# A change to a kernel

A Trainium2 kernel in raw Bass. Each change is traced through the code before it is run; then its result is given, and at the end why.

## The inputs

From the reference program:

~~~python
D_MODEL = 2048
BATCH = 1
SEQ = 256
DEPTH = 1
DEC_BATCH = 8
DEC_SEQ = 16
PAST_LEN = 256
CHUNK = 64
SWA_WIDTH = D_MODEL // 2
GLA_WIDTH = D_MODEL - SWA_WIDTH
SWA_HEAD_DIM = 64
SWA_HEADS = SWA_WIDTH // SWA_HEAD_DIM
SWA_KV_HEADS = max(1, SWA_HEADS // 8)
SWA_GROUP = SWA_HEADS // SWA_KV_HEADS
WINDOW = 128
WINDOW_CHUNKS = WINDOW // CHUNK
BAND = (WINDOW_CHUNKS + 1) * CHUNK
GLA_HEADS = 4
GLA_DV = GLA_WIDTH // GLA_HEADS
GLA_DK = GLA_DV // 2
GLA_GATE_RANK = 16
GLA_GATE_NORM = 16.0
GLA_BLOCK = 16
N_GROUPS = 4
EXPERTS_PER_GROUP = 8
N_EXPERTS = N_GROUPS * EXPERTS_PER_GROUP
TOP_K = 2
EXPERT_HIDDEN = D_MODEL // 4
MOE_BLOCK = 128
N_MOD = 6
EPS = 1e-6
NEG_INF = -1e30
IN_SIZES = (SWA_HEADS * SWA_HEAD_DIM, SWA_KV_HEADS * SWA_HEAD_DIM, SWA_KV_HEADS * SWA_HEAD_DIM,
            GLA_HEADS * GLA_DK, GLA_HEADS * GLA_DK, GLA_HEADS * GLA_DV, GLA_HEADS * GLA_DV,
            GLA_GATE_RANK)
D_IN = sum(IN_SIZES)
~~~

The reference program's inputs, by name, type and shape:

~~~text
x_prompt: float32 [1, 256, 2048]
x_sample: float32 [8, 16, 2048]
cache_swa_k: float32 [1, 8, 128, 2, 64]
cache_swa_v: float32 [1, 8, 128, 2, 64]
state_gla: float32 [1, 8, 4, 128, 256]
c_prompt: float32 [1, 2048]
c_sample: float32 [8, 2048]
g_mix_norm: float32 [1, 2048]
g_ffn_norm: float32 [1, 2048]
w_ada: float32 [1, 2048, 12288]
b_ada: float32 [1, 12288]
w_in: float32 [1, 2048, 4368]
attn_sinks: float32 [1, 16]
w_gla_gate: float32 [1, 16, 512]
b_gla_gate: float32 [1, 512]
g_gla_norm: float32 [1, 256]
w_out: float32 [1, 2048, 2048]
w_router_group: float32 [1, 2048, 4]
b_router_group: float32 [1, 4]
w_router_expert: float32 [1, 2048, 32]
b_router_expert: float32 [1, 32]
w_expert_gate: float32 [1, 32, 2048, 512]
w_expert_up: float32 [1, 32, 2048, 512]
w_expert_down: float32 [1, 32, 512, 2048]
g_final: float32 [2048]
~~~

## The kernel

This version passes the check below. Parts that the changes do not touch are left out, as marked.

~~~python
from contextlib import ExitStack
import concourse.bass as bass
from concourse import mybir
from concourse.alu_op_type import AluOpType as ALU
ACT = mybir.ActivationFunctionType
AX = mybir.AxisListType
F32 = mybir.dt.float32
I32 = mybir.dt.int32
U32 = mybir.dt.uint32
P = 128
D = 2048
KC = D // P
NT = 3
TOK = NT * P
NMOD = 6
DEC_B, DEC_T = 8, 16
# ... lines 17 to 23 left out
QN = 512
EPS = 1e-6
BIG = 4096.0
NEG = -1e30
# ... lines 28 to 39 stand in the diff
    if not isinstance(n, int) or n > 0:
        eng.wait_ge(sem, n)
# ... lines 42 to 51 left out
class Chain:
    def __init__(self, eng, sem):
        self.eng, self.sem, self.n, self.extra, self.at = eng, sem, 0, 0, 0
    def __call__(self, ins):
        ins.then_inc(self.sem, 1)
        self.n += 1
        self.eng.wait_ge(self.sem, self.extra + self.n)
    def count(self, ins):
        ins.then_inc(self.sem, 1)
        self.n += 1
    def wait(self):
        self.eng.wait_ge(self.sem, self.extra + self.n)
    def loop_from_one(self, per):
        self.n -= per
    def enter(self, i, per):
        self.at, self.per, self.extra = self.n, per, i * per
    def leave(self, times):
        assert self.n - self.at == self.per, (self.n - self.at, self.per)
        self.n, self.extra = self.at + times * self.per, 0
def encoder_step(nc, A, O):
    with ExitStack() as ctx:
        def sb(name, shape, dt=F32):
            return ctx.enter_context(nc.sbuf_tensor(name, shape, dt))
        def sem(name):
            return ctx.enter_context(nc.semaphore(name))
        ring = sb("ring", [P, RING * D])
        xbuf = sb("xbuf", [P, NT * D])
        hbuf = sb("hbuf", [P, KC * TOK])
        zbuf = sb("zbuf", [P, 16 * TOK])
        dbuf = sb("dbuf", [P, 2 * D])
        kva = sb("kva", [P, NT, 256])
        modr = sb("modr", [P, NMOD, QN])
        low = sb("low", [P, 1024])
        abT = low[:, 0:TOK]
# ... lines 86 to 89 left out
        ident = sb("ident", [P, P])
# ... lines 91 to 111 left out
        bank = [ctx.enter_context(nc.psum_tensor(f"bank{i}", [P, QN], F32)) for i in range(8)]
# ... lines 113 to 115 left out
        def unit(s):
            return ring[:, s * D:(s + 1) * D]
        def unit_pair(s):
            return ring[:, s * D:(s + 2) * D]
        arena = ring[:, PRE * D:RING * D]
        x = xbuf[:, :].rearrange("p (t d) -> p t d", t=NT)
        vr = xbuf[:, :].rearrange("p (a t c) -> p a t c", a=2, t=NT)
        hT = hbuf[:, :].rearrange("p (k n) -> p k n", k=KC)
# ... lines 124 to 131 stand in the diff
        empty = arena[:, 7200:7297].bitcast(I32)
        tri_le = arena[:, 6144:6272]
        after = arena[:, 6272:6400]
        tri_gts = arena[:, 6400:6528]
# ... lines 136 to 146 left out
        PT = dbuf[:, 3072:4096].rearrange("p (u n) -> p u n", u=2)
# ... lines 148 to 155 left out
        qdm = arena[:, 2048:3072].rearrange("p (u h n) -> p u h n", u=2, h=GH)
        kks = [arena[:, 3072:3584], kk]
        levels = modr[:, 0, :]
        until, causal = modr[:, 1, 0:128], modr[:, 1, 128:256]
# ... lines 160 to 166 stand in the diff
        br = kflat[:, 576:612]
        tab_a = hbuf[:, 5120:5152].bitcast(I32)
        tab_f = hbuf[:, 5152:5248].rearrange("p (q e) -> p q e", q=3)
        gbc = dbuf[:, :].rearrange("p (q c) -> p q c", q=2)
        mul_tmp = zbuf[:, 0:1536].rearrange("p (u c) -> p u c", u=NT)
# ... lines 172 to 182 left out
        gfin = hbuf[:, 2048:4096]
# ... lines 184 to 191 stand in the diff
        mods, modT_ps, modT_sb = sem("mods"), sem("modT_ps"), sem("modT_sb")
        h_prompt, h_sample = sem("h_prompt"), sem("h_sample")
        ev_a, ev_v = sem("ev_a"), sem("ev_v")
# ... lines 195 to 203 left out
        s_st = [sem("s_st0"), sem("s_st1")]
        kv_ps, s_new, inter, sp_out = sem("kv_ps"), sem("s_new"), sem("inter"), sem("sp_out")
        osq, r_exp, og_sb, ogT_ps, ogT_sb = sem("osq"), sem("r_exp"), sem("og_sb"), sem("ogT_ps"), sem("ogT_sb")
        gbc_ps, gbc_sb = sem("gbc_ps"), sem("gbc_sb")
        x_in2, x1, x1sq, x1sum = sem("x_in2"), sem("x1"), sem("x1sq"), sem("x1sum")
# ... lines 209 to 227 left out
        ada_v = w_ada.rearrange("(k p) (m c) -> p k m c", p=P, m=NMOD)
        in_v = w_in.rearrange("(k p) c -> p k c", p=P)
        out_v = w_out.rearrange("(k p) c -> p k c", p=P)
# ... lines 231 to 246 left out
        def o_bank(t, h):
# ... lines 248 to 312 stand in the diff
                    sp.dma_start(unit_pair(j), half_v.rearrange("p e f -> p (e f)")).then_inc(loaded[j], 16)
            expert(0, True)
            with sp.Fori(1, NE) as e:
                expert(e, False)
            sp.wait_ge(ov_rdy, 1)
            n_over = sp.value_load(ov_i[0:1, 0:1], min_val=0, max_val=NOVER)
            with sp.If(n_over > 0):
                with sp.Fori(0, n_over) as i:
                    e = sp.value_load(ov_i[0:1, bass.ds(i + 1, 1)], min_val=0, max_val=NE - 1)
                    for j in range(0, UE, 2):
                        sp.wait_ge(unit_used, U_MOE + UE * (NE - 1) + UE * i + j + 2)
# ... lines 324 to 328 left out
        def _(pool):
# ... lines 330 to 378 left out
            g.iota(token[:, :, :], [[TOK, 2], [P, NT]], base=0, channel_multiplier=1, allow_small_or_imprecise_dtypes=True)
            link(g.iota(tok_i[:, :], [[TOK, 2], [P, NT]], base=0, channel_multiplier=1))
            link(g.memset(half[0:64, :], 0.0))
            link(g.memset(half[64:128, :], 1.0))
# ... lines 383 to 395 stand in the diff
            g.dma_start(wgate[16:17, :], A["b_gla_gate"]).then_inc(small_in, 16)
            g.dma_start(gheadb[:, :], A["g_gla_norm"].broadcast_to([P, DV])).then_inc(small_in, 16)
            g.dma_start(sinkb[:, :], A["attn_sinks"].broadcast_to([P, SWA_H])).then_inc(small_in, 16)
            sk = A["attn_sinks"].rearrange("a (j h u) -> u h a j", j=SWA_KV, u=2)
            for u in range(2):
                for h in range(4):
                    r = 64 * u + 16 * h
                    g.dma_start(sinks_s[r:r + 16, :], sk[u, h].broadcast_to([16, SWA_KV]),
                                allow_slow_non_contiguous=True).then_inc(small_in, 16)
# ... lines 405 to 410 left out
            def pairs(m, w):
# ... lines 412 to 418 left out
                link(g.affine_select(out=right, in_=right, compare_op=ALU.is_ge, fill=0.0, base=w,
# ... lines 420 to 426 stand in the diff
            for m, value in ((until, 1.0 / 16.0), (causal, 1.0)):
# ... lines 428 to 433 left out
            pool.wait_ge(ev_a, 1)
            pool.wait_ge(ev_v, 1)
            for name, c in (("swa_k", 0), ("swa_v", 128)):
# ... lines 437 to 443 stand in the diff
            g.dma_start(wr[:, :, GRP:], A["w_router_expert"][0].rearrange("(k p) c -> p k c", p=P)).then_inc(router_in, 16)
            g.dma_start(br[:, 0:GRP], A["b_router_group"].broadcast_to([P, GRP])).then_inc(router_in, 16)
# ... lines 446 to 452 stand in the diff
            pool.wait_ge(s_new, 2)
            g.dma_start(O["gla_state_prompt"][0, 0].rearrange("h k v -> k h v"),
                        state.rearrange("p (h v) -> p h v", h=GH)).then_inc(sp_out, 16)
            for u in range(2):
                pool.wait_ge(s_new, 2 * u + 4)
                for q in range(4):
                    g.dma_start(so_v[2 * q + u], Sin[u][:, q, :].rearrange("p (h v) -> p h v", h=GH)).then_inc(s_st[u], 16)
            pool.wait_ge(og_sb, NT)
            for t in range(2):
                g.dma_start(x[:, t, :], A["x_prompt"][0, t * P:(t + 1) * P, :]).then_inc(x_in2, 16)
# ... lines 463 to 541 left out
        def _(pe):
            mm, tr = nc.tensor.matmul, nc.tensor.transpose
            pe.wait_ge(ident_ready, 1)
            pe.wait_ge(c_in, 32)
            for k in range(KC):
# ... lines 547 to 640 stand in the diff
            for q in range(4):
# ... lines 642 to 704 left out
            for s in range(24 + 3):
                if s < 24:
                    scores(s)
                if 0 <= s - 2 < 24:
# ... lines 709 to 716 stand in the diff
            pe.wait_ge(small_in, 16 * 15)
            pe.wait_ge(o_sb, 24)
            def gate_logits(t):
                mm(bank[5 + t][:, :], abT[:, t * P:(t + 1) * P], wgate, start=True, stop=True).then_inc(lg_ps, 1)
# ... lines 721 to 798 left out
            def mixed_T(t):
                pe.wait_ge(og_sb, t + 1)
                for c in range(8):
# ... lines 802 to 808 stand in the diff
            decays(0)
# ... lines 810 to 830 left out
            def spread(m, banks, before):
                for kind in range(2):
                    for q in range(4):
                        if kind:
                            pe.wait_ge(gbc_sb, before + q + 1)
                        r = slice(32 * q, 32 * q + 32)
# ... lines 837 to 860 stand in the diff
                if n == 1:
                    pe.wait_ge(x1, 5)
# ... lines 863 to 867 left out
                mm(bank[b + 1][:, :], sel[r, n // 4, :], modr[r, 3, :], start=True, stop=True).then_inc(bc_ps, 1)
# ... lines 869 to 905 left out
            pe.wait_ge(gbc_sb, 16)
            def rows_T(u, e, gat_need):
                pe.wait_ge(gat[u], gat_need)
                rows = xg[u].rearrange("p (n c) -> p c n", c=8)
                for c in range(8):
                    last = tr(bank[c // 4][:, (c % 4) * P:(c % 4 + 1) * P], rows[:, c, :], ident[:, :])
# ... lines 912 to 918 stand in the diff
                for j in range(8):
                    expert_landed(j, e)
                    w = unit(j).rearrange("p (k f) -> p k f", k=4)
# ... lines 922 to 927 left out
                    last.then_inc(unit_used, 1)
# ... lines 929 to 966 left out
        def _(act):
# ... lines 968 to 970 left out
            def inv_rms(sq, n_done, cols, out, n):
                act.wait_ge(sq, n_done)
                af(rs[:, 0, out], stat[:, cols], ACT.Ln, scale=1.0 / n, bias=stat[:, 45:46]).then_inc(rlog, 1)
# ... lines 974 to 977 left out
            rcount = [0]
# ... lines 979 to 985 stand in the diff
                    act.wait_ge(xsq, t)
                af(hbuf[:, 0:D], x[:, t, :], ACT.Square, accum_out=stat[:, t:t + 1]).then_inc(xsq, 1)
            inv_rms(xsq, 3, slice(0, NT), slice(0, NT), D)
# ... lines 989 to 1008 stand in the diff
                    act.wait_ge(silu_sb, 1)
                af(r_tmp[t % 2], vr[:, 1, t, :], ACT.Exp, scale=-1.0).then_inc(r_exp, 1)
            for i in range(4):
                act.wait_ge(unit_used, U_V + 4 * i + 4)
                for c in range(2):
                    o = 1024 * c + QN * (i % 2)
# ... lines 1015 to 1023 stand in the diff
            act.wait_ge(kT_ps, 1)
# ... lines 1025 to 1027 left out
            for s in range(24 + 3):
# ... lines 1029 to 1036 left out
                if 0 <= s - 2 < 24:
# ... lines 1038 to 1041 left out
                    src, dst = bank[4 + r % 2], PT[:, r % 2, :]
# ... lines 1043 to 1050 left out
                if 0 <= s - 3 < 24:
                    r = s - 3
                    act.wait_ge(o_ps, r + 1)
                    src = bank[6][:, 0:P]
# ... lines 1055 to 1186 left out
        def _(dve):
            link = Chain(dve, ch_v)
            v = nc.vector
            ts, tt, stt, cp = v.tensor_scalar, v.tensor_tensor, v.scalar_tensor_tensor, v.tensor_copy
# ... lines 1191 to 1193 left out
            def refine(done, cols, out, n):
                y, m, w = (rs[:, q, out] for q in range(3))
                dve.wait_ge(rstd, done)
                link_(ts(m, stat[:, cols], 1.0 / n, EPS, ALU.mult, ALU.add))
                link_(tt(w, y, y, ALU.mult))
                link_(tt(w, w, m, ALU.mult))
# ... lines 1200 to 1248 stand in the diff
                s_ = r_tmp[t % 2]
                link(ts(s_, s_, 1.0, None, ALU.add))
# ... lines 1251 to 1253 left out
                tt(r4, r4, gheadb[:, :].unsqueeze(1).broadcast_to([P, GH, DV]), ALU.mult).then_inc(silu_sb, 1)
            for i in range(4):
                dve.wait_ge(unit_used, U_V + 4 * i + 4)
# ... lines 1257 to 1264 stand in the diff
                    for t in range(NT):
                        silu_gain(t)
            dve.wait_ge(ev_a, 1)
# ... lines 1268 to 1274 stand in the diff
            dve.wait_ge(kT_ps, 1)
            for j in range(SWA_KV):
                last = cp(kT2[:, j, :], bank[j][:, 0:TOK])
# ... lines 1278 to 1280 left out
            dve.wait_ge(small_in, 16 * 15)
# ... lines 1282 to 1305 left out
            def soft_b(s):
# ... lines 1307 to 1311 left out
                for u in range(2):
# ... lines 1313 to 1329 stand in the diff
                stt(lg[:, t, :], bank[5 + t][:, :], 0.0, lg[:, t, :], ALU.min, ALU.subtract).then_inc(lg_sb, 1)
            def decayed(t):
                q3, k3 = zT[:, 8:12, t * P:(t + 1) * P], zT[:, 12:16, t * P:(t + 1) * P]
# ... lines 1333 to 1419 left out
            dve.wait_ge(s_in[1], 64)
# ... lines 1421 to 1443 stand in the diff
            for s, (n, t, q) in enumerate(H2_STEPS):
# ... lines 1445 to 1567 left out
                    y_copy(0, i + NE, 16 * 16 + 16 * i)
# ... lines 1569 to 1575 stand in the diff
                if t < 2:
                    dve.nop().then_inc(fin_rs, 1)
                    return
                stt(x[:, t, :], x[:, t, :], rs[:, 0, t:t + 1], gfin, ALU.mult, ALU.mult).then_inc(fin_rdy, 1)
# ... lines 1580 to 1612 left out
~~~

## The check

Each version is built for the chip and then run in the instruction-level simulator with its race detector on. The run must end, and the outputs must be finite and agree with the reference within bounds. A version can fail by a data race, a semaphore race, a deadlock, NaN or inf, wrong values, a read of memory that it has not written, or a refusal by the build. The simulator fills memory that was never written with NaN and refuses most reads of bytes that still belong to an earlier tile.

## Change 1, to the kernel above

~~~diff
--- before.py
+++ after.py
@@ -28,12 +28,10 @@
 COL_KV, COL_QB, COL_VB, COL_AB = 1024, 1280, 2304, 4352
 PRE = 8
 RING = 12
-U_ADA0 = 0
-U_KVA = 2 * KC
-U_T = U_KVA + 3
-U_V = U_T + 48
-U_ADA4 = U_V + 16
-U_OUT = U_ADA4 + 32
+U_AB = 8
+U_T = U_AB + 1
+U_V = U_T + 12
+U_OUT = U_V + 16
 U_MOE = U_OUT + 16
 UE = 12
 def wait_count(eng, sem, n):
@@ -124,8 +122,9 @@
         zT = zbuf[:, :].rearrange("p (k n) -> p k n", k=16)
         crow = zbuf[0:9, 0:D]
         ctmp = dbuf[:, 2560:2704].rearrange("p (k r) -> p k r", k=KC)
-        bias = arena[:, 0:2048].rearrange("p (m c) -> p m c", m=4)
-        mix_gain = arena[:, 3072:3584]
+        brow = zbuf[0:48, 2048:2176]
+        bcol = arena[:, 7600:7648]
+        pick = arena[:, 7648:7657]
         ffn_gain = arena[:, 5120:5632]
         modT = arena[:, 7300:7588].rearrange("p (m k r) -> p m k r", m=2, k=KC)
         cT = dbuf[:, 2048:2560].rearrange("p (k r) -> p k r", k=KC)
@@ -160,7 +159,7 @@
         state = zbuf[:, 0:1024]
         pre = zbuf[:, 1024:1536].rearrange("p (h n) -> p h n", h=GH)
         Sin = [dbuf[:, :].rearrange("p (q c) -> p q c", q=4),
-               ring[:, D:3 * D].rearrange("p (q c) -> p q c", q=4)]
+               ring[:, 5 * D:7 * D].rearrange("p (q c) -> p q c", q=4)]
         r_tmp = [arena[:, 1024 * u:1024 * u + 1024] for u in range(2)]
         kflat = kva[:, :, :].rearrange("p t c -> p (t c)")
         wr = kflat[:, 0:576].rearrange("p (k c) -> p k c", k=KC)
@@ -184,8 +183,11 @@
         yk = [ring[:, 4096 * t:4096 * t + 4096].rearrange("p (k d) -> p k d", k=2) for t in range(NT)]
         sqf = ring[:, 12288:14336]
         loaded = [sem(f"loaded{s}") for s in range(RING)]
-        unit_used = sem("unit_used")
-        x_in, c_in, small_in, cache_in, bias_in = (sem(n) for n in ("x_in", "c_in", "small_in", "cache_in", "bias_in"))
+        unit_used, ada_used = sem("unit_used"), sem("ada_used")
+        x_in = [sem("x_in0"), sem("x_in1"), sem("x_in_s")]
+        c_in, small_in, cache_in, bias_in = (sem(n) for n in ("c_in", "small_in", "cache_in", "bias_in"))
+        pick_sb, mod_t = sem("pick_sb"), sem("mod_t")
+        brow_in, brow_ps, bcol_sb, part_sb, ab_sb = (sem(n) for n in ("brow_in", "brow_ps", "bcol_sb", "part_sb", "ab_sb"))
         ident_ready, gate_zero, consts = sem("ident_ready"), sem("gate_zero"), sem("consts")
         c_exp, cT_ps, cT_sb = sem("c_exp"), sem("cT_ps"), sem("cT_sb")
         xsq, xn, xT_ps, xT_sb = sem("xsq"), sem("xn"), sem("xT_ps"), sem("xT_sb")
@@ -248,65 +250,77 @@
             if t == 2:
                 return bank[GO_BANKS[h]][:, 0:DV]
             return bank[5 + h // 2][:, (h % 2) * DV:(h % 2 + 1) * DV]
-        def loads_before(s):
-            return len(range(s, U_MOE, PRE)) if s < PRE else 0
+        loads = [0] * RING
+        landing = {}
+        def w_slot(n):
+            return n % 4
+        def a_slot(n):
+            return 4 + n % 4
         block = ctx.enter_context(nc.Block())
         @block.sync
         def _(sp):
             sp.dma_start(crow[0:1, :], A["c_prompt"]).then_inc(c_in, 16)
             sp.dma_start(crow[1:9, :], A["c_sample"]).then_inc(c_in, 16)
             for t in range(2):
-                sp.dma_start(x[:, t, :], A["x_prompt"][0, t * P:(t + 1) * P, :]).then_inc(x_in, 16)
-            sp.dma_start(x[:, 2, :], A["x_sample"].rearrange("b t d -> (b t) d")).then_inc(x_in, 16)
-            def fetch(n, src, dst=None, shift=0):
-                if n >= PRE:
-                    sp.wait_ge(unit_used, n - PRE + 1 + shift)
-                dst = unit(n % PRE) if dst is None else dst
-                sp.dma_start(dst, src).then_inc(loaded[n % PRE], 16)
+                sp.dma_start(x[:, t, :], A["x_prompt"][0, t * P:(t + 1) * P, :]).then_inc(x_in[t], 16)
+            sp.dma_start(x[:, 2, :], A["x_sample"].rearrange("b t d -> (b t) d")).then_inc(x_in[2], 16)
+            sp.dma_start(brow[0:32, :], A["b_ada"][0, 0:2 * D].rearrange("(k c) -> k c", c=P)).then_inc(brow_in, 16)
+            sp.dma_start(brow[32:48, :], A["g_mix_norm"][0].rearrange("(k c) -> k c", c=P)).then_inc(brow_in, 16)
             def quad(s):
                 return unit(s).rearrange("p (k c) -> p k c", k=4)
-            for m in range(2):
-                for k in range(KC):
-                    fetch(U_ADA0 + m * KC + k, ada_v[:, k, m, :])
-            for q in range(2):
-                n = U_KVA + q
-                fetch(n, in_v[:, 8 * q:8 * q + 8, COL_KV:COL_KV + 256],
-                      unit(n % PRE).rearrange("p (k c) -> p k c", k=8))
-            n = U_KVA + 2
-            fetch(n, in_v[:, :, COL_AB:COL_AB + 16], unit(n % PRE)[:, 0:256].rearrange("p (k c) -> p k c", k=KC))
-            with sp.Fori(0, 2) as a:
-                n = U_T
-                for b in range(2):
-                    for q in range(4):
-                        fetch(n, in_v[:, 4 * q:4 * q + 4, bass.ds(a * COL_QB + QN * b, QN)], quad(n % PRE), 24 * a)
-                        n += 1
-                    for k in range(8 * b, 8 * b + 8):
-                        fetch(n, ada_v[:, k, bass.ds(a + 2, 1), :].rearrange("p m c -> p (m c)"), None, 24 * a)
-                        n += 1
-            for i in range(4):
-                for q in range(4):
-                    n = U_V + 4 * i + q
-                    c = COL_VB + QN * ((i + 2) % 4)
-                    fetch(n, in_v[:, 4 * q:4 * q + 4, c:c + QN], quad(n % PRE))
-            for m in range(2):
-                for k in range(KC):
-                    fetch(U_ADA4 + m * KC + k, ada_v[:, k, 4 + m, :])
-            for i in range(4):
-                for q in range(4):
-                    n = U_OUT + 4 * i + q
-                    if n == U_OUT + 6:
-                        sp.wait_ge(s_st[1], 64)
-                    fetch(n, out_v[:, 4 * q:4 * q + 4, QN * i:QN * i + QN], quad(n % PRE))
+            def fetch_w(n, src, dst=None):
+                if n >= 4:
+                    sp.wait_ge(unit_used, n - 3)
+                slot = w_slot(n)
+                sp.dma_start(unit(slot) if dst is None else dst, src).then_inc(loaded[slot], 16)
+                loads[slot] += 1
+                landing["w", n] = 16 * loads[slot]
+            def fetch_a(n, src, dst=None):
+                if n >= 4:
+                    sp.wait_ge(ada_used, n - 3)
+                slot = a_slot(n)
+                sp.dma_start(unit(slot) if dst is None else dst, src).then_inc(loaded[slot], 16)
+                loads[slot] += 1
+                landing["a", n] = 16 * loads[slot]
+            def fetch_row(n):
+                m, k = 2 + (n - 32) // KC, n % KC
+                fetch_a(n, ada_v[:, k, m, :])
+            for g in range(4):
+                for j in range(8):
+                    m, u = j // 4, j % 4
+                    n = 8 * g + j
+                    fetch_a(n, ada_v[:, 4 * u:4 * u + 4, m, QN * g:QN * g + QN], quad(a_slot(n)))
+                fetch_w(2 * g, in_v[:, 4 * g:4 * g + 4, 0:QN], quad(w_slot(2 * g)))
+                n = 2 * g + 1
+                fetch_w(n, in_v[:, 4 * g:4 * g + 4, COL_KV:COL_KV + 256],
+                        unit(w_slot(n))[:, 0:1024].rearrange("p (k c) -> p k c", k=4))
+            fetch_w(U_AB, in_v[:, :, COL_AB:COL_AB + 16], unit(w_slot(U_AB))[:, 0:256].rearrange("p (k c) -> p k c", k=KC))
+            for i in range(12):
+                n, c = U_T + i, (QN, COL_QB, COL_QB + QN)[i // 4]
+                fetch_w(n, in_v[:, 4 * (i % 4):4 * (i % 4) + 4, c:c + QN], quad(w_slot(n)))
+                for a in range(32 + 32 * i // 12, 32 + 32 * (i + 1) // 12):
+                    fetch_row(a)
+            for i in range(16):
+                n, c = U_V + i, COL_VB + QN * ((i // 4 + 2) % 4)
+                fetch_w(n, in_v[:, 4 * (i % 4):4 * (i % 4) + 4, c:c + QN], quad(w_slot(n)))
+            for a in range(64, 96):
+                fetch_row(a)
+            for i in range(16):
+                n, c = U_OUT + i, QN * (i // 4)
+                fetch_w(n, out_v[:, 4 * (i % 4):4 * (i % 4) + 4, c:c + QN], quad(w_slot(n)))
             def expert(e, first):
                 for j in range(0, UE, 2):
                     if first:
-                        if j < PRE:
-                            last = max(n for n in range(U_MOE) if n % PRE in (j, j + 1))
+                        if j < 4:
+                            last = max(n for n in range(U_MOE) if w_slot(n) in (j, j + 1))
                             sp.wait_ge(unit_used, last + 1)
+                        elif j == 4:
+                            sp.wait_ge(ada_used, 96)
+                            sp.wait_ge(s_st[1], 64)
                         elif j == PRE:
                             sp.wait_ge(og_sb, NT)
                             sp.wait_ge(s_new, 6)
-                            sp.wait_ge(mods, NMOD + 2)
+                            sp.wait_ge(mods, 5)
                     else:
                         sp.wait_ge(unit_used, U_MOE + UE * (e - 1) + j + 2)
                     half_v = (eg_v, eu_v, ed_v)[j // 4][:, bass.ds(e, 1), j % 4 // 2, :]
@@ -383,13 +397,10 @@
             link(g.memset(empty[:, :], int(BIG)))
             g.memset(par_tmp[:, 0, 0:1], 0.0).then_inc(consts, 1)
             bv = A["b_ada"][0].rearrange("(m g c) -> g m c", m=NMOD, g=4)
-            gm = A["g_mix_norm"].rearrange("a (g c) -> g a c", g=4)
             gf = A["g_ffn_norm"].rearrange("a (g c) -> g a c", g=4)
             for q in range(4):
                 r = slice(32 * q, 32 * q + 32)
-                g.dma_start(bias[r, :, :], bv[q:q + 1, 0:4].broadcast_to([32, 4, QN])).then_inc(bias_in, 16)
-                g.dma_start(modr[r, 4:6, :], bv[q:q + 1, 4:6].broadcast_to([32, 2, QN])).then_inc(bias_in, 16)
-                g.dma_start(mix_gain[r].unsqueeze(1), gm[q:q + 1].broadcast_to([32, 1, QN])).then_inc(bias_in, 16)
+                g.dma_start(modr[r, 2:6, :], bv[q:q + 1, 2:6].broadcast_to([32, 4, QN])).then_inc(bias_in, 16)
             pool.wait_ge(gate_zero, 1)
             for q in range(4):
                 g.dma_start(wgate[32 * q:32 * q + 16, :], A["w_gla_gate"][0]).then_inc(small_in, 16)
@@ -420,7 +431,7 @@
                                      pattern=[[2 * w, n], [1, w]], channel_multiplier=-1))
                 link(g.affine_select(out=right, in_=right, compare_op=ALU.is_ge, fill=0.0, base=-w,
                                      pattern=[[-2 * w, n], [0, w]], channel_multiplier=1))
-            pool.wait_ge(modT_ps, 2)
+            pool.wait_ge(modT_ps, 8)
             blocks(levels[:, 0:P], False, 1.0 / 16.0)
             for l, w in enumerate((16, 32, 64)):
                 pairs(levels[:, (l + 1) * P:(l + 2) * P], w)
@@ -437,7 +448,6 @@
                 g.dma_start(O[name + "_prompt"][0, 0].rearrange("w j c -> w (j c)"), kva[:, 1, c:c + 128]).then_inc(kv_out, 16)
                 g.dma_start(O[name + "_sample"][0].rearrange("b t j c -> (b t) (j c)"), kva[:, 2, c:c + 128]).then_inc(kv_out, 16)
             pool.wait_ge(kv_out, 64)
-            pool.wait_ge(mods, 3)
             g.dma_start(v_new[:, :, :], O["swa_v_sample"][0].rearrange("b t j c -> t b (j c)")).then_inc(vnew_in, 16)
             pool.wait_ge(o_sb, 24)
             g.dma_start(wr[:, :, 0:GRP], A["w_router_group"][0].rearrange("(k p) c -> p k c", p=P)).then_inc(router_in, 16)
@@ -446,7 +456,7 @@
             g.dma_start(br[:, GRP:], A["b_router_expert"].broadcast_to([P, NE])).then_inc(router_in, 16)
             for q in range(4):
                 g.dma_start(ffn_gain[32 * q:32 * q + 32].unsqueeze(1), gf[q:q + 1].broadcast_to([32, 1, QN])).then_inc(router_in, 16)
-            pool.wait_ge(mods, 7)
+            pool.wait_ge(mods, 4)
             for u in range(2):
                 for q in range(4):
                     g.dma_start(Sin[u][:, q, :].rearrange("p (h v) -> p h v", h=GH), st_v[2 * q + u]).then_inc(s_in[u], 16)
@@ -547,94 +557,117 @@
                 last = tr(bank[5][:, 9 * k:9 * k + 9], crow[:, k * P:(k + 1) * P], ident[0:9, 0:9])
             last.then_inc(cT_ps, 1)
             pe.wait_ge(cT_sb, 1)
+            pe.wait_ge(brow_in, 32)
+            tr(bank[6][:, 128:176], brow, ident[0:48, 0:48]).then_inc(brow_ps, 1)
             def x_T(n):
                 t, q = n // 4, n % 4
                 pe.wait_ge(xn, t + 1)
-                if n >= 2:
-                    pe.wait_ge(xT_sb, n - 1)
+                if n >= 4:
+                    pe.wait_ge(xT_sb, n - 3)
                 for k in range(4):
-                    last = tr(bank[6 + n % 2][:, k * P:(k + 1) * P], x[:, t, (4 * q + k) * P:(4 * q + k + 1) * P], ident[:, :])
+                    last = tr(bank[n % 4][:, k * P:(k + 1) * P], x[:, t, (4 * q + k) * P:(4 * q + k + 1) * P], ident[:, :])
                 last.then_inc(xT_ps, 1)
-            def landed(n, extra=0):
-                pe.wait_ge(loaded[n % PRE], 16 * (n // PRE + 1) + extra)
-            def ada(b, n, k, extra=0):
-                landed(n, extra)
+            def landed_w(n):
+                pe.wait_ge(loaded[w_slot(n)], landing["w", n])
+                return unit(w_slot(n))
+            def landed_a(n):
+                pe.wait_ge(loaded[a_slot(n)], landing["a", n])
+                return unit(a_slot(n))
+            def ada_quarter(g, j):
+                m, u = j // 4, j % 4
+                w = landed_a(8 * g + j).rearrange("p (k c) -> p k c", k=4)
+                if u == 0 and g + m:
+                    pe.wait_ge(part_sb, 2 * g + m)
                 for q in range(4):
-                    last = mm(bank[b][32 * q:32 * q + 32, :], cT[:, k, :], unit(n % PRE)[:, q * QN:(q + 1) * QN],
+                    last = mm(bank[7][32 * q:32 * q + 32, :], cT[:, 4 * u + q, :], w[:, q, :], start=(u == 0), stop=(u == 3))
+                last.then_inc(ada_used, 1)
+            def columns(g, m):
+                pe.wait_ge(part_sb, 2 * g + m + 1)
+                pe.wait_ge(bcol_sb, 1)
+                if g + m:
+                    pe.wait_ge(modT_sb, 2 * g + m)
+                for c in range(4):
+                    last = mm(bank[6][:, 36 * m + 9 * c:36 * m + 9 * c + 9], modr[:, m, c * P:(c + 1) * P], pick, start=True, stop=True)
+                last.then_inc(modT_ps, 1)
+            def dense(g, p):
+                k = 4 * g + p // 2
+                wq = landed_w(2 * g).rearrange("p (k c) -> p k c", k=4)
+                wk = landed_w(2 * g + 1)[:, 0:1024].rearrange("p (k c) -> p k c", k=4)
+                pe.wait_ge(h_prompt, k + 1)
+                pe.wait_ge(h_sample, 2 * g + 2)
+                for c in (2, 3) if p % 2 else (0, 1):
+                    last = mm(bank[c][:, 0:TOK], wq[:, k % 4, c * P:(c + 1) * P], hT[:, k, :], start=(k == 0), stop=(k == KC - 1))
+                if p == 7:
+                    last.then_inc(unit_used, 1)
+                for t in (1, 2) if p % 2 else (0,):
+                    last = mm(bank[4 + t // 2][:, 256 * (t % 2):256 * (t % 2) + 256], hT[:, k, t * P:(t + 1) * P], wk[:, k % 4, :],
+                              start=(k == 0 and t != 1), stop=(k == KC - 1), skip_group_check=True)
+                if p == 7:
+                    last.then_inc(unit_used, 1)
+            def ada(b, n):
+                w, k = landed_a(n), n % KC
+                for q in range(4):
+                    last = mm(bank[b][32 * q:32 * q + 32, :], cT[:, k, :], w[:, q * QN:(q + 1) * QN],
                               start=(k == 0), stop=(k == KC - 1))
-                last.then_inc(unit_used, 1)
-            for m in range(2):
-                for k in range(KC):
-                    n = m * KC + k
-                    ada(4 + m, n, k)
-                    if n >= 8 and n % 2 == 0:
-                        x_T((n - 8) // 2)
-            for m in range(2):
-                pe.wait_ge(mods, 1 + 2 * m)
-                if m == 0:
-                    pe.wait_ge(xT_sb, 12)
-                for c in range(4):
-                    last = tr(bank[6 + m][:, c * P:(c + 1) * P], modr[:, m, c * P:(c + 1) * P], ident[:, :])
-                last.then_inc(modT_ps, 1)
-            def h_chunk(k):
-                pe.wait_ge(h_prompt, k + 1)
-                pe.wait_ge(h_sample, 2 * (k // 4) + 2)
-            for q in range(2):
-                n = U_KVA + q
-                landed(n)
-                w = unit(n % PRE).rearrange("p (k c) -> p k c", k=8)
-                for kk_ in range(8):
-                    k = 8 * q + kk_
-                    h_chunk(k)
-                    for t in range(NT):
-                        last = mm(bank[t][:, 0:256], hT[:, k, t * P:(t + 1) * P], w[:, kk_, :],
+                last.then_inc(ada_used, 1)
+            pe.wait_ge(pick_sb, 1)
+            for j in range(8):
+                ada_quarter(0, j)
+                if j >= 4:
+                    for n in range(3 * (j - 4), 3 * (j - 4) + 3):
+                        x_T(n)
+                if j == 5:
+                    columns(0, 0)
+            for g in range(1, 6):
+                for j in range(8):
+                    if 3 <= j and g <= 4:
+                        dense(g - 1, j - 3)
+                    elif j < 3 and g >= 2:
+                        dense(g - 2, j + 5)
+                    if g < 4:
+                        ada_quarter(g, j)
+                    if j == 1 and g <= 4:
+                        columns(g - 1, 1)
+                    if j == 5 and g < 4:
+                        columns(g, 0)
+            pe.wait_ge(modT_sb, 8)
+            w = landed_w(U_AB)[:, 0:256].rearrange("p (k c) -> p k c", k=KC)
+            for k in range(KC):
+                r = 32 * (k % 4)
+                last = mm(bank[6][r:r + 16, 0:TOK], w[:, k, :], hT[:, k, :], start=(k < 4), stop=(k >= KC - 4))
+            last.then_inc(unit_used, 1)
+            for i in range(12):
+                if i % 4 == 0:
+                    pe.wait_ge(ev_a, i // 4 + 1)
+                    pe.wait_ge(ev_v, i // 4 + 1)
+                w = landed_w(U_T + i).rearrange("p (k c) -> p k c", k=4)
+                for kk_ in range(4):
+                    k = 4 * (i % 4) + kk_
+                    for c in range(4):
+                        last = mm(bank[c][:, 0:TOK], w[:, kk_, c * P:(c + 1) * P], hT[:, k, :],
                                   start=(k == 0), stop=(k == KC - 1))
                 last.then_inc(unit_used, 1)
-            n = U_KVA + 2
-            landed(n)
-            w = unit(n % PRE)[:, 0:256].rearrange("p (k c) -> p k c", k=KC)
-            for k in range(KC):
-                r = 32 * (k % 4)
-                last = mm(bank[3][r:r + 16, 0:TOK], w[:, k, :], hT[:, k, :], start=(k < 4), stop=(k >= KC - 4))
-            last.then_inc(unit_used, 1)
-            def block_T(n, extra):
-                for q in range(4):
-                    landed(n + q, extra)
-                    w = unit((n + q) % PRE).rearrange("p (k c) -> p k c", k=4)
-                    for kk_ in range(4):
-                        k = 4 * q + kk_
-                        for c in range(4):
-                            last = mm(bank[c][:, 0:TOK], w[:, kk_, c * P:(c + 1) * P], hT[:, k, :],
-                                      start=(k == 0), stop=(k == KC - 1))
-                    last.then_inc(unit_used, 1)
-            def block_V(n, extra):
-                for q in range(4):
-                    landed(n + q, extra)
-                    w = unit((n + q) % PRE).rearrange("p (k c) -> p k c", k=4)
-                    for kk_ in range(4):
-                        k = 4 * q + kk_
-                        for t in range(NT):
-                            last = mm(bank[t][:, :], hT[:, k, t * P:(t + 1) * P], w[:, kk_, :],
-                                      start=(k == 0), stop=(k == KC - 1))
-                    last.then_inc(unit_used, 1)
-            with pe.Fori(0, 2) as a:
-                for b in range(2):
-                    pe.wait_ge(ev_a, 2 * a + (1 + b))
-                    pe.wait_ge(ev_v, 2 * a + (1 + b))
-                    block_T(U_T + 12 * b, 48 * a)
-                    if b == 0:
-                        pe.wait_ge(mods, a + 3)
-                    for k in range(8 * b, 8 * b + 8):
-                        ada(4, U_T + 4 + 4 * b + k, k, 48 * a)
-            for i in range(4):
-                pe.wait_ge(ev_a, 5 + i)
-                pe.wait_ge(ev_v, 5 + i)
-                block_V(U_V + 4 * i, 0)
+                for a in range(32 + 32 * i // 12, 32 + 32 * (i + 1) // 12):
+                    if a == 32 + KC:
+                        pe.wait_ge(mods, 1)
+                    ada(7, a)
+            for i in range(16):
+                if i % 4 == 0:
+                    pe.wait_ge(ev_a, i // 4 + 4)
+                    pe.wait_ge(ev_v, i // 4 + 4)
+                w = landed_w(U_V + i).rearrange("p (k c) -> p k c", k=4)
+                for kk_ in range(4):
+                    k = 4 * (i % 4) + kk_
+                    for t in range(NT):
+                        last = mm(bank[t][:, :], hT[:, k, t * P:(t + 1) * P], w[:, kk_, :],
+                                  start=(k == 0), stop=(k == KC - 1))
+                last.then_inc(unit_used, 1)
             pe.wait_ge(kdup_sb, 1)
             pe.wait_ge(cache_in, 80)
-            pe.wait_ge(mods, 5)
-            pe.wait_ge(ev_a, 9)
-            pe.wait_ge(ev_v, 9)
+            pe.wait_ge(mods, 2)
+            pe.wait_ge(ab_sb, 1)
+            pe.wait_ge(ev_a, 8)
+            pe.wait_ge(ev_v, 8)
             for j in range(SWA_KV):
                 for t in range(NT):
                     last = tr(bank[j][:, t * P:(t + 1) * P], kdup[:, t, j, :, :].rearrange("p u c -> p (u c)"), ident[:, :])
@@ -709,8 +742,8 @@
                     probs_T(s - 2)
                 for n in range(min(32 * s // 26, 32), min(32 * (s + 1) // 26, 32)):
                     if n == KC:
-                        pe.wait_ge(mods, 6)
-                    ada(7, U_ADA4 + n, n % KC)
+                        pe.wait_ge(mods, 3)
+                    ada(7, 64 + n)
                 if 0 <= s - 3 < 24:
                     values(s - 3)
             pe.wait_ge(consts, 1)
@@ -802,7 +835,7 @@
                     last = tr(bank[5 + c // 4][:, (c % 4) * P:(c % 4 + 1) * P], vr[:, 0, t % 2, c * P:(c + 1) * P], ident[:, :])
                     if c % 4 == 3:
                         last.then_inc(ogT_ps, 1)
-            pe.wait_ge(mods, 7)
+            pe.wait_ge(mods, 4)
             for t in range(NT):
                 gate_logits(t)
             pe.wait_ge(gla_consts, 1)
@@ -837,24 +870,21 @@
                         mm(bank[banks[q]][:, :], sel[r, kind, :], modr[r, m, :], start=True, stop=True).then_inc(gbc_ps, 1)
             pe.wait_ge(ogT_sb, 2 * NT)
             spread(2, GATE_BANKS[0], 0)
-            with pe.Fori(0, 2) as a:
-                for b in range(2):
-                    for q in range(4):
-                        n = U_OUT + 4 * b + q
-                        landed(n, 16 * a)
-                        w = unit(n % PRE).rearrange("p (k c) -> p k c", k=4)
-                        if q == 0:
-                            pe.wait_ge(x1, a + 1 if b == 0 else 2 * a + 1)
-                            if b:
-                                pe.wait_ge(gbc_sb, 8)
-                        for kk_ in range(4):
-                            k = 4 * q + kk_
-                            for t in range(NT):
-                                last = mm(bank[3 * b + t][:, :], hT[:, k, t * P:(t + 1) * P], w[:, kk_, :],
-                                          start=(k == 0), stop=(k == KC - 1))
-                        last.then_inc(unit_used, 1)
+            for i in range(16):
+                w = landed_w(U_OUT + i).rearrange("p (k c) -> p k c", k=4)
+                b = i // 4
+                if i % 4 == 0:
+                    pe.wait_ge(x1, max(b, 1))
+                    if b == 1:
+                        pe.wait_ge(gbc_sb, 8)
+                for kk_ in range(4):
+                    k = 4 * (i % 4) + kk_
+                    for t in range(NT):
+                        last = mm(bank[3 * (b % 2) + t][:, :], hT[:, k, t * P:(t + 1) * P], w[:, kk_, :],
+                                  start=(k == 0), stop=(k == KC - 1))
+                last.then_inc(unit_used, 1)
             pe.wait_ge(router_in, 128)
-            pe.wait_ge(mods, NMOD + 2)
+            pe.wait_ge(mods, 5)
             def spread_norm(n):
                 if n == 0:
                     pe.wait_ge(gbc_sb, 8)
@@ -912,7 +942,7 @@
                 last.then_inc(eT_ps, 1)
             def expert_landed(j, e):
                 j -= j % 2
-                pe.wait_ge(loaded[j], 16 * loads_before(j) + 16 + e * 16)
+                pe.wait_ge(loaded[j], 16 * loads[j] + 16 + e * 16)
             def up(u, e, t_need):
                 pe.wait_ge(eT_v, t_need)
                 pe.wait_ge(eT_a, t_need)
@@ -979,7 +1009,7 @@
             act.wait_ge(cT_ps, 1)
             af(ctmp.rearrange("p k r -> p (k r)"), bank[5][:, 0:9 * KC], ACT.Exp, scale=-1.0).then_inc(c_exp, 1)
             for t in range(NT):
-                act.wait_ge(x_in, 48)
+                act.wait_ge(x_in[t], 16)
                 if t == 0:
                     act.wait_ge(ident_ready, 1)
                 if t:
@@ -989,20 +1019,21 @@
             for n in range(12):
                 t, q = n // 4, n % 4
                 act.wait_ge(xT_ps, n + 1)
-                cp(hT[:, 4 * q:4 * q + 4, t * P:(t + 1) * P], bank[6 + n % 2][:, :].rearrange("p (k c) -> p k c", k=4)).then_inc(xT_sb, 1)
-            act.wait_ge(modT_sb, 2)
+                cp(hT[:, 4 * q:4 * q + 4, t * P:(t + 1) * P], bank[n % 4][:, :].rearrange("p (k c) -> p k c", k=4)).then_inc(xT_sb, 1)
             act.wait_ge(xT_sb, 12)
             for k in range(KC):
+                if k % 4 == 0:
+                    act.wait_ge(modT_sb, k // 2 + 2)
                 af(hT[:, k, 0:2 * P], hT[:, k, 0:2 * P], ACT.Identity, scale=modT[:, 1, k, 0:1], bias=modT[:, 0, k, 0:1]).then_inc(h_prompt, 1)
-            act.wait_ge(unit_used, U_KVA + 3)
-            cp(kva[:, 0, :], bank[0][:, 0:256])
-            cp(kva[:, 1, :], bank[1][:, 0:256]).then_inc(ev_a, 1)
-            with act.Fori(0, 2) as a:
-                for b in range(2):
-                    act.wait_ge(unit_used, 24 * a + (U_T + 12 * b + 4))
-                    for c in range(2):
-                        last = cp(zT[:, bass.ds(8 * a + (4 * b + c), 1), :].rearrange("p a n -> p (a n)"), bank[c][:, 0:TOK])
-                    last.then_inc(ev_a, 1)
+            act.wait_ge(unit_used, U_AB)
+            for c in range(2):
+                cp(zT[:, c, :], bank[c][:, 0:TOK])
+            cp(kva[:, 0:2, :].rearrange("p t c -> p (t c)"), bank[4][:, :]).then_inc(ev_a, 1)
+            for i in range(1, 4):
+                act.wait_ge(unit_used, U_T + 4 * i)
+                for c in range(2):
+                    last = cp(zT[:, 4 * i + c, :], bank[c][:, 0:TOK])
+                last.then_inc(ev_a, 1)
             vflat = xbuf[:, :].rearrange("p (a c) -> p a c", a=2)
             def sigmoid_exp(t):
                 if t == 2:
@@ -1015,9 +1046,8 @@
                     last = cp(vflat[:, 1 - i // 2, o:o + QN], bank[c][:, :])
                 last.then_inc(ev_a, 1)
                 if i == 1:
-                    act.wait_ge(mods, 5)
-                    act.wait_ge(ev_a, 7)
-                    act.wait_ge(ev_v, 7)
+                    act.wait_ge(ev_a, 6)
+                    act.wait_ge(ev_v, 6)
                     for t in range(NT):
                         sigmoid_exp(t)
             act.wait_ge(silu_sb, NT)
@@ -1200,49 +1230,65 @@
                 link_(ts(w, w, -0.5, 1.5, ALU.mult, ALU.add))
                 link_(tt(y, y, w, ALU.mult))
             link_ = Chain(dve, ch_r)
+            dve.wait_ge(ident_ready, 1)
+            for q in range(4):
+                last = cp(pick[32 * q:32 * q + 32, :], ident[32 * q:32 * q + 32, 32 * q:32 * q + 9])
+            last.then_inc(pick_sb, 1)
             dve.wait_ge(c_exp, 1)
             link(ts(ctmp, ctmp, 1.0, None, ALU.add))
             link(v.reciprocal(ctmp, ctmp))
             tt(cT[:, :, 0:9], bank[5][:, 0:9 * KC].rearrange("p (k r) -> p k r", k=KC), ctmp, ALU.mult).then_inc(cT_sb, 1)
+            dve.wait_ge(brow_ps, 1)
+            cp(bcol[:, 0:16], bank[6][:, 128:144])
+            ts(bcol[:, 16:32], bank[6][:, 144:160], 1.0, None, ALU.add)
+            cp(bcol[:, 32:48], bank[6][:, 160:176]).then_inc(bcol_sb, 1)
             refine(1, slice(0, NT), slice(0, NT), D)
             for t in range(NT):
                 ts(x[:, t, :], x[:, t, :], rs[:, 0, t:t + 1], None, ALU.mult).then_inc(xn, 1)
             dve.wait_ge(consts, 1)
-            dve.wait_ge(bias_in, 16 * 12)
-            dve.wait_ge(unit_used, KC)
-            tt(modr[:, 0, :], bank[4][:, :], bias[:, 0, :], ALU.add).then_inc(mods, 1)
-            dve.wait_ge(unit_used, 2 * KC)
-            tt(modr[:, 1, :], bank[5][:, :], bias[:, 1, :], ALU.add).then_inc(mods, 1)
-            dve.wait_ge(mods, 2)
-            stt(modr[:, 1, :], modr[:, 1, :], 1.0, mix_gain, ALU.add, ALU.mult).then_inc(mods, 1)
-            for m in range(2):
-                dve.wait_ge(modT_ps, m + 1)
-                src = bank[6 + m][:, :].rearrange("p (c g r) -> p g c r", c=4, g=4)[:, :, :, 0:9]
-                cp(modT[:, m, :, :].rearrange("p (g c) r -> p g c r", g=4), src).then_inc(modT_sb, 1)
-            dve.wait_ge(modT_sb, 2)
-            dve.wait_ge(xT_sb, 12)
-            for q in range(4):
-                hs = hT[:, 4 * q:4 * q + 4, 256:384].rearrange("p k (b n) -> p k b n", b=DEC_B)
+            last_mod = Chain(dve, mod_t)
+            for g in range(4):
+                for m in range(2):
+                    dve.wait_ge(ada_used, 8 * g + 4 * m + 4)
+                    cp(modr[:, m, :], bank[7][:, :]).then_inc(part_sb, 1)
+                    dve.wait_ge(modT_ps, 2 * g + m + 1)
+                    src = bank[6][:, 36 * m:36 * m + 36].rearrange("p (c r) -> p c r", r=9)
+                    out = modT[:, m, 4 * g:4 * g + 4, :]
+                    c0 = 16 * m + 4 * g
+                    if m == 0:
+                        tt(out, src, bcol[:, c0:c0 + 4].unsqueeze(2).broadcast_to([P, 4, 9]), ALU.add).then_inc(modT_sb, 1)
+                    else:
+                        last_mod(tt(out, src, bcol[:, c0:c0 + 4].unsqueeze(2).broadcast_to([P, 4, 9]), ALU.add))
+                        tt(out, out, bcol[:, 32 + 4 * g:36 + 4 * g].unsqueeze(2).broadcast_to([P, 4, 9]), ALU.mult).then_inc(modT_sb, 1)
+                dve.wait_ge(modT_sb, 2 * g + 2)
+                dve.wait_ge(xT_sb, 12)
+                hs = hT[:, 4 * g:4 * g + 4, 256:384].rearrange("p k (b n) -> p k b n", b=DEC_B)
                 for m, op in ((1, ALU.mult), (0, ALU.add)):
-                    c = modT[:, m, 4 * q:4 * q + 4, 1:9].unsqueeze(3).broadcast_to([P, 4, DEC_B, DEC_T])
+                    c = modT[:, m, 4 * g:4 * g + 4, 1:9].unsqueeze(3).broadcast_to([P, 4, DEC_B, DEC_T])
                     tt(hs, hs, c, op).then_inc(h_sample, 1)
                     if m == 1:
-                        dve.wait_ge(h_sample, 2 * q + 1)
-            dve.wait_ge(unit_used, U_KVA + 3)
-            cp(kva[:, 2, :], bank[2][:, 0:256])
+                        dve.wait_ge(h_sample, 2 * g + 1)
+            dve.wait_ge(unit_used, U_AB)
+            cp(kva[:, 2, :], bank[5][:, 0:256])
+            for c in range(2, 4):
+                last = cp(zT[:, c, :], bank[c][:, 0:TOK])
+            last.then_inc(ev_v, 1)
+            dve.wait_ge(unit_used, U_AB + 1)
             for q in range(4):
-                last = cp(abT[32 * q:32 * q + 16, :], bank[3][32 * q:32 * q + 16, 0:TOK])
-            last.then_inc(ev_v, 1)
-            with dve.Fori(0, 2) as a:
-                for b in range(2):
-                    dve.wait_ge(unit_used, 24 * a + (U_T + 12 * b + 4))
-                    for c in range(2, 4):
-                        last = cp(zT[:, bass.ds(8 * a + (4 * b + c), 1), :].rearrange("p a n -> p (a n)"), bank[c][:, 0:TOK])
-                    last.then_inc(ev_v, 1)
-                dve.wait_ge(unit_used, 24 * a + (U_T + 24))
-                m = bass.ds(a + 2, 1)
-                tt(modr[:, m, :].rearrange("p m c -> p (m c)"), bank[4][:, :],
-                   bias[:, m, :].rearrange("p m c -> p (m c)"), ALU.add).then_inc(mods, 1)
+                last = cp(abT[32 * q:32 * q + 16, :], bank[6][32 * q:32 * q + 16, 0:TOK])
+            last.then_inc(ab_sb, 1)
+            def row_mod(m, b):
+                dve.wait_ge(ada_used, 16 * (m + 1))
+                dve.wait_ge(bias_in, 64)
+                tt(modr[:, m, :], bank[b][:, :], modr[:, m, :], ALU.add).then_inc(mods, 1)
+            for i in range(1, 4):
+                if i == 2:
+                    row_mod(2, 7)
+                dve.wait_ge(unit_used, U_T + 4 * i)
+                for c in range(2, 4):
+                    last = cp(zT[:, 4 * i + c, :], bank[c][:, 0:TOK])
+                last.then_inc(ev_v, 1)
+            row_mod(3, 7)
             vflat = xbuf[:, :].rearrange("p (a c) -> p a c", a=2)
             def silu_gain(t):
                 dve.wait_ge(r_exp, t + 1)
@@ -1257,8 +1303,8 @@
                 o = 2048 + QN * (i % 2)
                 cp(vflat[:, 1 - i // 2, o:o + QN], bank[2][:, :]).then_inc(ev_v, 1)
                 if i == 0:
-                    dve.wait_ge(ev_a, 5)
-                    dve.wait_ge(ev_v, 5)
+                    dve.wait_ge(ev_a, 4)
+                    dve.wait_ge(ev_v, 4)
                     link(ts(zT[:, 8:12, :], zT[:, 8:12, :], DK ** -0.5, None, ALU.mult))
                 if i == 1:
                     dve.wait_ge(small_in, 16 * 15)
@@ -1268,7 +1314,6 @@
             for u in range(2):
                 last = cp(kdup[:, :, :, u, :], kva[:, :, 0:128].rearrange("p t (j c) -> p t j c", j=SWA_KV))
             last.then_inc(kdup_sb, 1)
-            dve.wait_ge(unit_used, U_ADA4)
             for j in range(SWA_KV):
                 for b in range(DEC_B):
                     cp(q_s[:, b, j, :].rearrange("p (h n) -> p h n", h=4), zT[:, 4 * j:4 * j + 4, 256 + 16 * b:272 + 16 * b])
@@ -1313,17 +1358,14 @@
                     p = sS[s % 3][:, u * n:(u + 1) * n]
                     last = ts(p, p, st[:, 4 + u:5 + u], None, ALU.mult)
                 last.then_inc(p_sb, 1)
-            def late_mod(m):
-                dve.wait_ge(unit_used, U_ADA4 + KC * (m - 3))
-                tt(modr[:, m, :], bank[7][:, :], modr[:, m, :], ALU.add).then_inc(mods, 1)
             for s in range(25):
                 if s == 13:
-                    late_mod(4)
+                    row_mod(4, 7)
                 if s < 24:
                     soft_a(s)
                 if s:
                     soft_b(s - 1)
-            late_mod(5)
+            row_mod(5, 7)
             dve.wait_ge(o_sb, 24)
             def log_sigmoid(t):
                 dve.wait_ge(lg_ln, t + 1)
@@ -1421,23 +1463,19 @@
             for n in range(1, 4):
                 sample_states(n)
             dve.wait_ge(router_in, 128)
-            dve.wait_ge(mods, NMOD + 1)
+            dve.wait_ge(mods, 4)
             stt(modr[:, 4, :], modr[:, 4, :], 1.0, ffn_gain, ALU.add, ALU.mult).then_inc(mods, 1)
             dve.wait_ge(gbc_sb, 8)
             dve.wait_ge(x_in2, 48)
             dve.nop().then_inc(x1, 1)
-            with dve.Fori(0, 2) as a:
-                link.enter(a, 6)
-                for b in range(2):
-                    dve.wait_ge(unit_used, 8 * a + (U_OUT + 4 * b + 4))
-                    dve.wait_ge(x1, 2 * a + (b + 1))
-                    for t in range(NT):
-                        g_ = gbc[:, t // 2, bass.ds(1024 * a + QN * b, QN)]
-                        xs = x[:, t, bass.ds(1024 * a + QN * b, QN)]
-                        link(tt(mul_tmp[:, t, :], bank[3 * b + t][:, :], g_, ALU.mult))
-                        last = tt(xs, xs, mul_tmp[:, t, :], ALU.add)
-                    last.then_inc(x1, 1)
-                link.leave(2)
+            for b in range(4):
+                dve.wait_ge(unit_used, U_OUT + 4 * b + 4)
+                dve.wait_ge(x1, b + 1)
+                for t in range(NT):
+                    xs = x[:, t, QN * b:QN * b + QN]
+                    link(tt(mul_tmp[:, t, :], bank[3 * (b % 2) + t][:, :], gbc[:, t // 2, QN * b:QN * b + QN], ALU.mult))
+                    last = tt(xs, xs, mul_tmp[:, t, :], ALU.add)
+                last.then_inc(x1, 1)
             dve.wait_ge(x1sq, 4 * NT)
             v.tensor_reduce(stat[:, 0:NT], x1_parts, AX.X, ALU.add).then_inc(x1sum, 1)
             refine(5, slice(0, NT), slice(0, NT), D)
@@ -1569,7 +1607,7 @@
             with dve.Else():
                 dve.nop()
             fin = Chain(dve, ev_v)
-            fin.n = 9
+            fin.n = 8
             dve.wait_ge(gfin_in, 16)
             def normed(t):
                 refine(t + 6, slice(t, t + 1), slice(t, t + 1), D)
~~~

### Trace

1. The diff, hunk by hunk.
 - Constants: units renumbered to U_AB=8, U_T=9, U_V=21, U_OUT=37, U_MOE=53.
 - Views: `bias` and `mix_gain` go; `brow` (zbuf rows 0-47, columns 2048-2175), `bcol` (arena 7600-7647) and `pick` (arena 7648-7656) come. `Sin[1]` moves to ring units 5-6.
 - Semaphores: `ada_used`, `x_in[3]`, `mod_t`, `brow_in`, `brow_ps`, `bcol_sb`, `part_sb`, `ab_sb`, `pick_sb`.
 - SP: two rings of four slots, w in 0-3 and a in 4-7.
 - Pool: bias into `modr[r, 2:6]`; waits renumbered.
 - PE: quarter adaLN in bank 7, columns in bank 6, dense in banks 0-5, AB in bank 6.
 - ACT and DVE: evacuations, `mods` counts, an unrolled output loop, `fin.n = 8`.

2. Slot counts. Weights n=0..52 use slot n%4: slot 0 gets 14 loads (0,4,...,52), slots 1-3 get 13 each. Adaln n=0..95 gives 24 per slot 4-7. `fetch_w(n)` waits `unit_used >= n-3`, which is unit n-4 released. PE must release in n order. In `dense`, p==7 releases 2g and then 2g+1, in order. AB is 9th, T 10-21, V 22-37, OUT 38-53. Total 53 = U_MOE. `landing` and `loads` are filled in the sync body, which is traced before the PE body as it stands first in the block; `landed_w` reads `landing["w", n]` later. Closed.

3. SP order against PE order. SP is in order, so a blocked fetch holds later ones. Group g: eight a-fetches, then w 2g and 2g+1. Fetch a(8g+7) needs `ada_used >= 8g+4`, reached when PE runs quarters of group g up to j=3. On PE in trip g (1..3), `dense(g-1,0)` comes at j=3 before `ada_quarter(g,3)`. It needs w 2(g-1), fetched after group g-1, before group g's a-fetches: fine. It also needs `h_prompt` 4(g-1)+1, from `modT_sb` 2(g-1)+2, which needs `columns(g-1,1)`, issued at j=1 of trip g. Then w 2g at g=2 is n=4, needing `unit_used >= 1`, released by `dense(0,7)`; dense(0,*) runs at trip 1 j=3..7 for p=0..4, and at trip 2 j=0..2 for p=5..7. Before `dense(0,7)` PE needs `ada_quarter(2,0)` and `(2,1)`, fetched before w4. At trip 2 j=2 dense(0,7) runs before ada_quarter(2,2). w4 is then free; SP's a23 needs ada_used 20. No cycle. w6 at g=3 needs unit 2, released at trip 3 j=2: a24 and a25 are already fetched by then. Unit 8 (AB) needs `unit_used >= 5`, from dense(2,7) at trip 4 j=2, with nothing further from SP needed. Row fetches a=32 to 35 need `ada_used >= 29` to 32, all from trip 3. Closed.

4. T phase. SP per i: w(9+i), then 2 or 3 rows. w(9+i) needs `unit_used >= 6+i`; PE consumes in the same interleave. In the attention loop rows 64-95 are fetched before OUT units; OUT n=37 needs `unit_used >= 34`, given in V. a-fetch 64+n needs `ada_used` 61+n. Closed.

5. Does bank 7 get reused before its reader? Quarter (g,m) u=0 waits `part_sb >= 2g+m`; the copy of the previous half increments it. PE at trip 1 j=0 waits part_sb 2; DVE's second copy needs only `ada_used >= 8`, but DVE first needs `modT_ps >= 1`, from `columns(0,0)` at j=5 of group 0. That call waits part_sb 1, bcol_sb and no modT_sb. Quarter (0,4) waits part_sb 1. No cycle. Later: DVE at g=1 reaches part copy after h_sample, which waits `xT_sb >= 12`, from ACT copies of `x_T`. x_T(n) waits xn and xT_sb n-3, all within group 0. Good. Row 32 in bank 7 starts after `modT_sb >= 8`, hence after the last copy. Row 48 waits mods 1, row 64 waits mods 2 (before transposes), row 80 mods 3. `row_mod(2,7)` waits ada_used 48 and comes at i==2 on DVE, before ev_v 3. PE: rows 32-47 finish by i=5 (32+32*6/12=48); at i=6, a=48 waits mods 1. ev_v 2 at i=4 comes before row_mod(2). Good; i=8 waits ev_v 3, after row_mod and `unit_used >= 17`, reached after i=7. Good.

6. Bank 6: brow_ps writes columns 128-175, `columns` 0-71. Columns wait bcol_sb, which fires on the last of three DVE instructions. Those three write disjoint ranges, and DVE reads complete in queue order behind the last. The first column matmul starts after that. `columns(0,1)` waits modT_sb 1; on DVE m==1, `last_mod(...)` reads the bank and waits before the multiply. Next columns wait modT_sb counts. AB in bank 6 waits modT_sb 8. Is cT in bank 5 free for dense's bank 5? `cT_sb` is waited. Banks 0-3: dense begins after h_prompt, which follows xT_sb 12. Is x_T(0..2), at j=4, before columns? The banks differ. The transpose into bank 6 and DVE's use of bank 5: separate.

7. Dense accumulation. Banks 4,5: t=0 with start at k=0 clears bank 4, t=1 without start in the same bank then overwrites cleared columns, t=2 starts in bank 5. p even gives t=0, first. k for p=0..7 at g: 4g+p//2. Good. By the Trainium skill's PSUM page one start per bank with disjoint columns is the valid idiom. AB in bank 6 writes 16 partitions at r, one quadrant each. Good.

8. `modr[:, m]` reuse: DVE's copy for (g+1,0) overwrites `modr[:,0]`; columns(g,0) must be read. DVE waited `modT_ps >= 2g+1` earlier. Rows 0..127 of modr: bank 7 is written 32 rows per q by `cT[:, 4u+q, :]`, whose columns 9-31 hold zeros; the old `ada` also used all 32. `pick` contracts over all 128 partitions with identity rows 32q..32q+8, so unused rows get weight 0; each quadrant carries partial sums over k=4u+q. The sum is complete. `pick` copies partition 32q from ident columns 32q..32q+8: correct. modT chunk 4g+c: correct.

9. Overlap of new arena views. `modT` ends at 7588, `bcol` 7600-7648, `pick` to 7657; arena is 4*2048=8192 wide. `empty` 7200-7297 is clear. Left-out views there cannot be checked. `brow` at zbuf 2048-2175 lies beyond `crow` (0-2047). Its reader is PE's transpose; zT chunks written later follow modT chains. zT column c=2,3 covers 768-1151, and 2048 falls in chunk 5, evacuated later.

10. Pool: levels in `modr[:,0]` and causal in `modr[:,1]` after `modT_ps >= 8`: the last columns have read modr[:,1]. `modr[:,0]` was read by the seventh. Good. `modr[r,2:6]` DMA is guarded by `bias_in >= 64` = 4*16.

11. Mods renumbering: row 2→1, 3→2, 4→3, 5→4, ffn stt→5. `pool.wait_ge(mods, 4)` then loads `Sin[1]` into units 5-6. At mods 4 `ada_used` is 96, so slots 5,6 are fully read by PE. `expert(0)` at j==4 waits ada_used 96 and `s_st[1] >= 64`. Units 5-6 are in pairs 4-5 and 6-7, both after that. But does `s_st[1]` wait for every sample state? s_st[1] stores 4*16=64, once. Good. The first expert pair j=0: last w in slots 0,1 is 52; wait 53. Semaphore base `loads[j]` for even j: slot 0 has 14, 2 has 13, 4 and 6 have 24, 8 and 10 zero. Pair increments land on the even one only. Good.

12. The `loaded` semaphores with one in flight per slot: a refetch needs the release, and PE released after waiting. Slots 1,3,5,7 finish unshared. Fine. Does `yk`, using ring 0-12287, conflict? Unchanged, late.

13. `s_st[1]` in OUT: removed wait there, since `Sin[1]` was at units 1-2 and OUT now uses 0-3. Other old tenants of units 0-7 in left-out lines might be named; the printed `sqf` and `yk` are late.

14. ev counts: first 1, T three → 4, V four → 8. V wait on PE i//4+4: 4..7. `ev_a 8` final; `fin.n = 8` with ev_v 1+3+4=8. ACT at i==1 waits ev 6. DVE at i==0 after V block 0 gives ev 5, waits 4 for zT. `x` overwritten by vflat: the last x readers are x_T, all done. ACT's removed `mods 5` guard before `sigmoid_exp` writes `r_tmp`, arena 0-2047: the old `bias` lived there and is gone. Good.

15. kva evacuation: ACT copies bank 4 (512 columns: t=0,1) to kva 0:2, contiguous. zT chunks: i=0 gives 0-3, and columns 0,QN,COL_QB,COL_QB+QN follow. abT moves to `ab_sb`; PE waits ab_sb before kT. AB rows in bank 6 are read before attention uses bank 6. ACT reading bank 0-1, then 4, ev_a fires on the last. `wait_ge(unit_used, U_AB)` =8. PE's AB matmul goes to bank 6 alone. Good.

16. Removed `dve.wait_ge(unit_used, U_ADA4)` ahead of q_s copies: it ordered V and rows 2-3 matmuls done before `q_s`, which sits in an unseen buffer. DVE has just waited `kdup` inputs and V `unit_used` 37, and `row_mod(3,7)` needed ada_used 64. Equivalent cover. hT uses by V are done. Pool's removed `mods 3` before `v_new` is different: old mods 3 meant modr adaLN 0-1 finished, by then implied by ev_v 1.

17. x1 in the output: DVE nop→1, b gives 2..5. PE b=0,1 wait 1, b=2 waits 2 (banks 0-2 drained by b=0), b=3 waits 3. `spread_norm` waits x1 5. `link` in the unrolled loop counts plainly 3 per b, 12 total, matching the old leave(2) of 6. `mul_tmp[:, t]` is rewritten at b after `dve.wait_ge(x1, b+1)`, which the last add of b-1 raised. Good.

18. Does `last_mod` count right? Four increments, waits 1..4. m==1 `tt` reads out after it. ACT waits modT_sb k//2+2: 2,4,6,8. Good. `xT_sb` copies on banks 0-3: x_T(n) waits n-3. ACT 12 copies before modulation. Good.

19. The riskiest access is `Sin[1]` in adaLN slots 5-6, closed by `pool.wait_ge(mods, 4)` and SP's `s_st[1]` wait. The next is bank 6 shared by three uses, closed by `modT_sb >= 8`. No printed line leaves a failure, so the forecast is a pass, with doubt kept for unseen arena tenants.

Verdict before the run: it passes the check (chance of passing: 75 in 100).

### Result

The version passed the check. It also gave the right result on a Trainium2 chip.

## Why change 1 passed

A near version failed with a data race:

~~~text
RaceCondition: Single-core race (core 0)
WRITE(ring) without proper synchronization with prior op WRITE(ring) that updates loaded0 to 224, but this WRITE only waited on loaded0 >= 208. Both are SDMA packets (numbered per (queue, engine) ring, over the whole run, in the order their producers registered them): prior is packets on HWDGE queue of SP (qSPDynamicHW) engines 0,1,2,3,4,5,6,7,8,9,10,11,12,13,14,15 (#155 on engine 0); current is packets on HWDGE queue of SP (qSPDynamicHW) engines 0,1,2,3,4,5,6,7,8,9,10,11,12,13,14,15 (#156 on engine 0): same ring (engine 0), but no packet from #155 up to (not including) #156 carries DMB or WB, [cut]
[cut]
~~~

From that version to this one:

~~~diff
--- before.py
+++ after.py
@@ -313,5 +313,6 @@
                     if first:
                         if j < 4:
-                            sp.wait_ge(unit_used, U_MOE - 2 + j)
+                            last = max(n for n in range(U_MOE) if w_slot(n) in (j, j + 1))
+                            sp.wait_ge(unit_used, last + 1)
                         elif j == 4:
                             sp.wait_ge(ada_used, 96)
~~~

The place where the near version broke was the hand-over of the four weight slots to the first expert. Weight units are 0 to 52 (`U_MOE` is 53), and with `n % 4` slot 0 gets 14 loads, slots 1 to 3 get 13. The last tenant of slots 0 and 1 is unit 52, in slot 0, so `max(n for n in range(U_MOE) if w_slot(n) in (j, j + 1))` gives 52 and SP waits `unit_used` 53. PE releases unit 52 only after waiting `loaded0` for 14·16 = 224, so the expert write follows both that load and its read.

The near version waited `U_MOE - 2 + j`, that is 51 for j=0. That shows only unit 50 released, and hence unit 48, slot 0's 13th load: 13·16 = 208. The message says exactly that: prior write takes `loaded0` to 224, the new write had only waited for 208. For j=2 the old line gave 53, where 52 (last tenant 51) suffices.

The rule comes from the message and the DMA skill page: two DMAs on one queue are not ordered in their writes; waiting for the full completion count orders them. Here the count reaches SP through PE's release.

The trace in hindsight. The forecast was right. Step 11 decided it: "last w in slots 0,1 is 52; wait 53", resting on the 14 and 13 loads counted in step 2; both recount correctly. Step 9 is false in one figure: "zT column c=2,3 covers 768-1151"; chunks are 384 wide, so these two cover 768 to 1535. Its conclusion stands, since 2048 falls in chunk 5 (1920 to 2303). Steps 9, 13 and 16 rested partly on left-out views (arena tenants, other users of units 0 to 7, the place of `q_s`); the pass shows no fault from them in the simulator, and the chip run gave the right result. The trace weighed `Sin[1]` as riskiest, while the near failure lay in the w slots that step 11 also closed.

To carry over. When a ring of slots is re-split and its load count is no multiple of the slot count, compute for each slot its last tenant and check that the next user's wait covers that tenant's release, since DMAs on one queue do not order their writes.
